# A change to a kernel

A Trainium2 kernel in raw Bass. Each change is traced through the code before it is run; then its result is given, and at the end why.

## The inputs

From the reference program:

~~~python
D_MODEL = 1024
BATCH = 1
SEQ = 1024
DEPTH = 1
N_META = 16
D_MIX = D_MODEL
LRU_WIDTH = D_MIX // 2
LRU_HEADS = 8
LRU_HEAD_DIM = LRU_WIDTH // LRU_HEADS
LRU_CONV = 4
LRU_C = 8.0
MLA_HEADS = 8
QK_NOPE = 64
QK_ROPE = 32
QK_DIM = QK_NOPE + QK_ROPE
V_DIM = (D_MIX - LRU_WIDTH) // MLA_HEADS
Q_LORA = 256
KV_LORA = 128
ROPE_THETA = 10000.0
Q_BLOCK = 128
D_FF = 2816
FFN_CONV = 3
EPS = 1e-6
NEG_INF = -1e30
IN_COLS = 2 * LRU_WIDTH + Q_LORA + KV_LORA + QK_ROPE
kernel_name = "hymba_rglru_mla_convglu_encoder"
_drawn_inputs = setup_inputs
def setup_inputs(seed: int = 0) -> dict:
    key = jax.random.key(seed)
    ks = jax.random.split(key, 32)
    f32 = jnp.float32
    def nrm(k, shape, fan_in):
        return jax.random.normal(k, shape, f32) * (fan_in ** -0.5)
    def gain(k, shape):
        return 1.0 + 0.02 * jax.random.normal(k, shape, f32)
    L = DEPTH
    a0 = jax.random.uniform(ks[10], (L, 2, LRU_WIDTH), f32, 0.9, 0.999)
    return {
        "x": jax.random.normal(ks[0], (BATCH, SEQ, D_MODEL), f32),
        "meta_tokens": jax.random.normal(ks[1], (N_META, D_MODEL), f32),
        "norm_mix_g": gain(ks[2], (L, D_MODEL)),
        "w_in": nrm(ks[3], (L, D_MODEL, IN_COLS), D_MODEL),
        "conv_lru_w": nrm(ks[4], (L, LRU_CONV, LRU_WIDTH), LRU_CONV),
        "conv_lru_b": 0.01 * jax.random.normal(ks[5], (L, LRU_WIDTH), f32),
        "lru_w_a": nrm(ks[6], (L, 2, LRU_HEADS, LRU_HEAD_DIM, LRU_HEAD_DIM), LRU_HEAD_DIM),
        "lru_b_a": 0.1 * jax.random.normal(ks[7], (L, 2, LRU_WIDTH), f32),
        "lru_w_x": nrm(ks[8], (L, 2, LRU_HEADS, LRU_HEAD_DIM, LRU_HEAD_DIM), LRU_HEAD_DIM),
        "lru_b_x": 0.1 * jax.random.normal(ks[9], (L, 2, LRU_WIDTH), f32),
        "lru_lambda": jnp.log(a0) - jnp.log1p(-a0),
        "lru_gate_g": gain(ks[11], (L, LRU_WIDTH)),
        "q_latent_g": gain(ks[12], (L, Q_LORA)),
        "w_uq": nrm(ks[13], (L, Q_LORA, MLA_HEADS * QK_DIM), Q_LORA),
        "kv_latent_g": gain(ks[14], (L, KV_LORA)),
        "w_ukv": nrm(ks[15], (L, KV_LORA, MLA_HEADS * (QK_NOPE + V_DIM)), KV_LORA),
        "q_norm_g": gain(ks[16], (L, QK_DIM)),
        "k_norm_g": gain(ks[17], (L, QK_DIM)),
        "mla_out_g": gain(ks[18], (L, MLA_HEADS * V_DIM)),
        "w_out": nrm(ks[19], (L, D_MIX, D_MODEL), D_MIX),
        "norm_ffn_g": gain(ks[20], (L, D_MODEL)),
        "w_ffn_up": nrm(ks[21], (L, D_MODEL, 2 * D_FF), D_MODEL),
        "conv_ffn_w": nrm(ks[22], (L, FFN_CONV, D_FF), FFN_CONV),
        "conv_ffn_b": 0.01 * jax.random.normal(ks[23], (L, D_FF), f32),
        "w_ffn_down": nrm(ks[24], (L, D_FF, D_MODEL), D_FF),
    }
def setup_inputs(seed=0):
    import zlib
    import numpy as np
    out = dict(_drawn_inputs(seed))
    spreads = {}
    factors = {'lru_b_a': 4.846,
     'lru_b_x': 3.138,
     'lru_gate_g': 5.191,
     'q_latent_g': 5.53,
     'kv_latent_g': 3.043,
     'q_norm_g': 5.045,
     'k_norm_g': 5.48,
     'mla_out_g': 5.512,
     'norm_ffn_g': 5.176,
     'conv_ffn_b': 8.0}
    for name, (base, spread) in spreads.items():
        noise = np.random.default_rng([zlib.crc32(name.encode()), seed]).standard_normal(out[name].shape)
        drawn = base * np.exp(spread * noise) if base else spread * noise
        out[name] = __import__('jax').numpy.asarray(drawn.astype(out[name].dtype))
    for name, factor in factors.items():
        out[name] = (out[name] * factor).astype(out[name].dtype)
    return out
~~~

## The kernel

This version passes the check below. Parts that the changes do not touch are left out, as marked.

~~~python
from contextlib import ExitStack
import numpy as np
import concourse.bass as bass
from concourse import mybir
F32 = mybir.dt.float32
F32R = mybir.dt.float32r
ACT = mybir.ActivationFunctionType
ALU = mybir.AluOpType
AX = mybir.AxisListType
P = 128
D = 1024
KD = D // P
META = 16
SEQ = 1024
T = META + SEQ
XT = SEQ // P
NT = XT + 1
LRU = 512
LF = LRU // P
# ... lines 20 to 22 left out
NOPE, ROPE = 64, 32
# ... lines 24 to 27 left out
NFF = FF // P
# ... lines 29 to 62 left out
def split_products(nc, out, w_h, w_l, x_h, x_l, first, last):
    nc.tensor.matmul(out, w_h, x_h, start=first, stop=False)
    nc.tensor.matmul(out, w_h, x_l, start=False, stop=False)
    return nc.tensor.matmul(out, w_l, x_h, start=False, stop=last)
M_SMALL = 0
M_YL = 1400
M_A = M_YL + LF * T
# ... lines 70 to 93 left out
M_LRU = M_XC1 + T
# ... lines 95 to 102 left out
def front_phase(nc, place, con, yl, qk, v, bank, dram, sem):
# ... lines 104 to 113 left out
    A, X, W = ([place(f"lru_{name}{d}", M_LRU + T * (3 * d + i), (T,)) for d in range(2)]
# ... lines 115 to 144 left out
    half = ROPE // 2
# ... lines 146 to 150 left out
        return LOAD_CH if (kind, f) in (("x", 0), ("c", 0)) else CH
# ... lines 152 to 175 left out
    def wait_read(eng, u):
        if u in act_reads:
            eng.wait_ge(sem["read_act"], act_reads.index(u) + 1)
        else:
            eng.wait_ge(sem["read_dve"], dve_reads.index(u) + 1)
    def last_user(b, n):
        return next((units[m] for m in range(n - 1, -1, -1) if bank_no[m] == b), None)
    LOADS = [(META, 0)] + [(P, META + P * i) for i in range(XT)]
# ... lines 184 to 205 left out
    with nc.Block() as block:
        @block.sync
        def _(sp):
            def load_x(j):
                if j == 0:
                    sp.dma_start(x_meta[0:META], dram["meta_tm"]).then_inc(sem["x_meta_in"], 16)
# ... lines 212 to 214 left out
                sp.dma_start(x_sb[(j - 1) % 4], dram["x_tm"][P * j - P:P * j, :]).then_inc(sem["xt_in"][(j - 1) % 4], 16)
            def load_w(n):
                if n >= 3:
                    wait_tile(sp, tiles[n - 3])
                if tiles[n][0] == "k":
                    sp.dma_start(w_raw[n % 3][:, :, 0:ROPE], dram["w_k"]).then_inc(sem["w_in"][n % 3], 16)
                else:
                    m = n if n < 7 else n - 1
                    sp.dma_start(w_raw[n % 3], dram["w_in"][m]).then_inc(sem["w_in"][n % 3], 16)
            def load_gw(f):
                if f:
                    wait_tile(sp, ("G", f - 1))
                sp.dma_start(gw_raw, dram["gate_w"][f]).then_inc(sem["gw_in"], 16)
            sp.dma_start(par, dram["par"]).then_inc(sem["par_in"], 16)
            sp.dma_start(ident, dram["ident"]).then_inc(sem["ident_in"], 16)
            load_x(0)
            load_x(1)
            sp.dma_start(mix_g, dram["mix_g"].unsqueeze(0).broadcast_to([P, D])).then_inc(sem["mix_g_in"], 16)
# ... lines 233 to 241 left out
            for name in ("gqk", "rope_c", "rope_s"):
                sp.dma_start(con[name], dram[name]).then_inc(sem["con_in"], 16)
# ... lines 244 to 258 left out
            sp.dma_start(uq_raw, dram["w_uq"].rearrange("(k p) n -> p k n", p=P)).then_inc(sem["uq_in"], 16)
            sp.dma_start(ukv_raw, dram["w_ukv"]).then_inc(sem["ukv_in"], 16)
        @block.gpsimd
        def _(pool):
# ... lines 263 to 303 left out
        def _(act):
# ... lines 305 to 312 left out
            def square_x(j):
                n, _ = LOADS[j]
# ... lines 315 to 319 left out
            def std_x(j):
                n, _ = LOADS[j]
# ... lines 322 to 359 left out
            def decay(f, between):
# ... lines 361 to 364 left out
                for d in range(2):
                    nc.scalar.activation(W[d], A[d], ACT.Tanh, bias=p2[d], scale=p2[d]).then_inc(sem["w_tanh"], 1)
# ... lines 367 to 370 left out
                for d in range(2):
                    nc.scalar.activation(A[d], A[d], ACT.Exp, bias=n4[d], scale=n4[d]).then_inc(sem["a_exp"], 1)
# ... lines 373 to 478 left out
        def _(dve):
# ... lines 480 to 488 left out
            def var_x(j):
                n, _ = LOADS[j]
# ... lines 491 to 493 left out
            def scale_x(j):
                n, _ = LOADS[j]
# ... lines 496 to 528 left out
            def low_c(k, c):
                c0, cn = chunk(("c", k, c))
                g = col("q_g", k) if k < 2 else col("kv_g", 0)
                dve.wait_ge(sem["c_hi"], c_units.index(("c", k, c)) + 1)
# ... lines 533 to 556 left out
            def recurrence(f):
# ... lines 558 to 569 left out
                nc.vector.tensor_tensor(yl[:, f, :], yl[:, f, :], W[1], ALU.add).then_inc(sem["lru_sum"], 1)
            def gate_out(f):
                dve.wait_ge(sem["lru_sum"], f + 1)
                wait_read(dve, ("g", f, 2))
                nc.vector.tensor_tensor(yl[:, f, :], yl[:, f, :], gel, ALU.mult).then_inc(sem["y_lru"], 1)
# ... lines 575 to 664 left out
            def sum_q(i):
                st = stat[0:rows(i), i % 2]
                dve.wait_ge(sem["q_squares"], i + 1)
                nc.vector.tensor_reduce(st[:, 16:24], qsq[0:rows(i)], AX.X, ALU.add).then_inc(sem["q_summed"], 1)
            def sum_k(i):
                st = stat[0:rows(i), i % 2]
                dve.wait_ge(sem["k_squares"], i + 1)
                nc.vector.tensor_reduce(st[:, 24:32], ksq[0:rows(i)], AX.X, ALU.add).then_inc(sem["k_summed"], 1)
# ... lines 673 to 710 left out
        def _(pe):
# ... lines 712 to 718 left out
            def transpose_x(j):
                n, _ = LOADS[j]
# ... lines 721 to 740 left out
            def gate_products(f):
                pe.wait_ge(sem["gw_lo"], f + 1)
                pe.wait_ge(sem["xc_lo"], f + 1)
                for u in units_of("G", f):
                    _, _, d, w, c = u
# ... lines 746 to 808 left out
M_YM = M_2
M_ATT = M_YM + (KD // 2) * (SEQ + 2)
SLOTS = NT
STACK = 80
PAIRS = XT // 2
NB = 7
PC = NB * (KD // 2) * P
M_XH = M_YL
M_H = M_XH + PAIRS * PC
M_R1 = M_H + XT * D
M_XL = M_YM + (KD // 2) * (SEQ + 2) - 2 * PC
M_R2 = M_XL + PAIRS * PC
M_WO = M_R1
# ... lines 822 to 829 left out
def attention_out_phase(nc, place, con, qk, v, yl, ym, res_t, x_h, x_l, up_raw, s_h, s_l, halo, bank, dram, sem):
# ... lines 831 to 848 left out
    x_one = place("x_one", M_ATT + 2 * T, (T,))[QK:QK + 2]
    x_all = place("x_all", M_ATT + 4 * T + 2 * T, (T,))[QK:QK + NX]
    x_row = place("x_row", M_ATT + 2 * T, (T,), parts=NX)
    M_Z = at
    assert M_Z % 8 == 0
# ... lines 854 to 857 left out
    def s_ps(g):
        return bank(2 * (g % 2), 2)
    o_ps = bank(4, 2)
# ... lines 861 to 867 left out
    def side_jobs(h, s):
        places = [None] * 4
        for plan, head in [(PREPARE, h + 1), (META_QUERIES, h), (LRU_SUMS, h)]:
            if 0 <= head < HEADS and not (plan is META_QUERIES and h != END) and not (plan is LRU_SUMS and h != END - 2):
                for i, kind in enumerate(plan.get(s, NONE)):
                    if kind:
                        assert places[i] is None
# ... lines 875 to 878 left out
    number = {j: n for n, j in enumerate(jobs)}
# ... lines 880 to 882 left out
    def side_of(j):
        n = number[j]
        return bank([6, 7, 0, 1, 2, 3][n % 6] if n < first else 6 + (n - first) % 2, 1)
# ... lines 886 to 890 left out
    def hi_upto(j):
        return sum(HIGH.get(i[0], 0) for i in jobs[:number[j]])
# ... lines 893 to 895 left out
    gain = {w: con["par"][0:QK, COLS["qk_g"] + i:COLS["qk_g"] + i + 1] for i, w in enumerate("qk")}
# ... lines 897 to 902 left out
    def y_of(h):
        return ym[half_of(h), h // 2, 0:SEQ]
# ... lines 905 to 907 left out
    def recip_row(eng, h):
# ... lines 909 to 911 left out
        eng.dma_start(dram["recip"].rearrange("(a b) -> a b", b=XT), rs).then_inc(sem["recip_row"], 16)
        eng.wait_ge(sem["recip_row"], 16 * (h + 1))
        if h:
            eng.wait_ge(sem["y_mul"], h)
# ... lines 916 to 923 stand in the diff
    raw0 = [place(f"wo_raw0{b}", at + half * b, (half,)) for b in range(3)] + [place("wo_raw07", M_ATT, (half,))]
    at += 3 * half
    y_sq2 = place("y_sq2", M_ATT + 4 * T, (SEQ + 2,))
    yl_h = [place(f"yl_h{b}", at + half * b, (LF, P), F32R) for b in range(2)]; at += 2 * half
    yl_l = [place(f"yl_l{b}", (M_QK, M_WO + KD * half)[b], (LF, P), F32R) for b in range(2)]
# ... lines 929 to 935 stand in the diff
    y_l = [place(f"y_l{b}", at + 2048 * b + 1024, (KD, P), F32R) for b in range(2)]; at += 4096
    hn = [place(f"hn{b}", at + D * b, (D,)) for b in range(2)]; at += 2 * D
    tb = [place(f"tok_sum{b}", at + half * b, (half,)) for b in range(3)]; at += 3 * half
    fg = place("ffn_g", at, (D,)); at += D
# ... lines 940 to 946 stand in the diff
    r_y, ss2, r2 = [stat[:, NT * w:NT * w + NT] for w in range(2)], stat[:, 32:32 + NT], stat[:, 48:48 + NT]
    def out_rows(i):
        return P if i < XT else 2
    def sum_cols(w, i):
        if w:
            return ym_cols(i)
        return slice(2 + P * i, 2 + P * i + P) if i < XT else slice(0, 2)
    def yl_cols(i):
        return slice(META + P * i, META + P * i + P) if i < XT else slice(META - 2, META)
# ... lines 956 to 994 stand in the diff
        return hn[t % 2]
    def hn_source(n):
        p, name = divmod(n, NB)[0], BLOCKS[n % NB]
        a, b = hn
        return {"b11": a[:, 0:half], "b21": a[:, half:], "b22": b[:, half:], "t1": tb[0], "t3": b[:, 0:half],
# ... lines 1000 to 1003 left out
    def block_ps(n):
        return bank(4 + n % 4)
    NBLK = PAIRS * NB
    def blocks_in(t):
        if t < 2:
            return []
        if t > NT - 1:
            return list(range(NBLK - 5, NBLK))
        p, odd = divmod(t - 2, 2)
        if odd:
            return [NB * p + j for j in (2, 3, 4, 5)]
        return ([NB * p - 1] if p else []) + [NB * p, NB * p + 1]
    with nc.Block() as block:
        @block.sync
        def _(sp):
            for h in range(HEADS):
                if h == END:
                    sp.wait_ge(sem["ysum"], 4)
                    for k in range(4):
                        sp.dma_start(raw_of(k), dram["w_out"][P * k:P * k + P, 0:half]).then_inc(sem["wo_a"][k], 16)
# ... lines 1024 to 1028 left out
                if h == END:
                    sp.wait_ge(sem["side_done"], number[("tm", END)] + 1)
                    for i in range(4):
                        sp.dma_start(res_t[:, i, :], dram["x_tm"][P * i:P * i + P, :]).then_inc(sem["res_a"], 16)
                if h:
                    recip_row(sp, h - 1)
            for i in range(4, XT):
                sp.dma_start(res_t[:, i, :], dram["x_tm"][P * i:P * i + P, :]).then_inc(sem["res_b"], 16)
            sp.wait_ge(sem["s_done"], SLOTS * END)
            for k in range(LF, KD):
# ... lines 1039 to 1056 stand in the diff
            def settle(ins):
                sets[0] += 1
                ins.then_inc(sem["b_set"], 1)
# ... lines 1060 to 1068 left out
            for kind, j in ORDER:
                pieces = y_pieces(kind, j)
                for m, (y, high, low_part) in enumerate(pieces):
                    pool.wait_ge(sem["y_hi"], y_count(kind, j) - len(pieces) + m + 1)
                    nc.gpsimd.tensor_tensor(low_part, y, f32(high), ALU.subtract).then_inc(sem["y_lo"], 1)
        @block.scalar
        def _(act):
            def job(j):
# ... lines 1077 to 1106 left out
                      .then_inc(sem["side_read_act"], 1)
                    return
                else:
# ... lines 1110 to 1118 stand in the diff
                k = m % KD
# ... lines 1120 to 1126 stand in the diff
                nc.scalar.activation(sq, y, ACT.Square).then_inc(sem["ysq"], 1)
            def std_y(w):
                act.wait_ge(sem["y_var"], 2 * w + 1)
# ... lines 1130 to 1133 left out
            def out_jobs(h, s):
                if 1 <= h <= LF and s == 0:
                    if h >= 3:
                        act.wait_ge(sem["ysum"], h - 2)
                    square(y_sum if h == 1 else y_sq, yl[:, h - 1, META - 2:])
                if (h, s) == (END - 2, 3):
                    std_y(0)
                if (h, s) == (END - 2, 2):
                    act.wait_ge(sem["side_done"], number[("ys", END - 2)] + 1)
                    act.wait_ge(sem["y_mul"], 4)
                    square(y_sum[:, 0:SEQ], ym[:, 0, 0:SEQ])
                if (h, s) == (END - 2, 4):
                    act.wait_ge(sem["ysum"], 3)
                    square(y_sq[:, 0:SEQ], ym[:, 1, 0:SEQ])
                if h == END - 1 and s >= 5:
                    split_w(s - 5)
                if (h, s) == (END, 1):
                    split_y("L", 0)
                if (h, s) == (END, 2):
                    act.wait_ge(sem["wo_lo"], 4)
                if (h, s) == (END, 3):
                    act.wait_ge(sem["y_mul"], 6)
                    square(y_sq2[:, 0:SEQ], ym[:, 2, 0:SEQ])
                if h == END and s in (2, 4, 5, 7, 8):
                    split_y("L", {2: 1, 4: 2, 5: 3, 7: 4, 8: 5}[s])
# ... lines 1159 to 1192 left out
            for m in range(LF, KD):
                split_w(m)
            split_y("L", 6)
            split_y("L", 7)
# ... lines 1197 to 1219 stand in the diff
                    act.wait_ge(sem["tok_sum"], 4 * p + 4)
                nc.scalar.activation(hn_of(t)[0:n], res(i)[0:n], ACT.Square, accum_out=ss2[0:n, t:t + 1]).then_inc(sem["h_sq"], 1)
            def std_h(t):
                n = out_rows(second[t])
                act.wait_ge(sem["h_var"], t + 1)
                nc.scalar.activation(ss2[0:n, t:t + 1], ss2[0:n, t:t + 1], ACT.Sqrt).then_inc(sem["h_std"], 1)
# ... lines 1226 to 1238 stand in the diff
                square_h(t)
                for n in blocks[1:1 if t == NT - 2 else 3]:
                    high_h(n)
                std_h(t)
                for n in blocks[1 if t == NT - 2 else 3:]:
                    high_h(n)
                if t == 1:
                    act.wait_ge(sem["up_in"][0], 16)
                    nc.scalar.activation(s_h[0], up_raw[:, 0].rearrange("p (k n) -> p k n", k=4), ACT.Copy)\
                      .then_inc(sem["up_hi"], 1)
            act.wait_ge(sem["halo_t"], 1)
            nc.scalar.activation(halo, bank(0)[:, 0:2 * KD].rearrange("p (k n) -> p k n", n=2)[:, :, 1], ACT.Copy)\
              .then_inc(sem["halo_in"], 1)
        @block.vector
        def _(dve):
# ... lines 1254 to 1264 left out
            def split_w(m):
                k = m % KD
                g = par[:, COLS["out_g"] + k:COLS["out_g"] + k + 1]
                dve.wait_ge(sem["wo_hi"], m + 1)
                if m == KD:
                    dve.wait_ge(sem["wo_mm"], XT + 1)
                nc.vector.scalar_tensor_tensor(out=wo(m // KD, k)[1], in0=raw_of(m), scalar=g,
                                               in1=f32(wo(m // KD, k)[0]), op0=ALU.mult, op1=ALU.subtract)\
                  .then_inc(sem["wo_lo"], 1)
            def sum_y(n, squares, sq, k):
                dve.wait_ge(sem["ysq"], squares)
                if n > 1:
                    dve.wait_ge(sem["ysum"], n - 1)
                w = SEQ if n > 3 else SEQ + 2
                nc.vector.tensor_tensor(y_sum[:, 0:w], y_sum[:, 0:w], sq[:, 0:w], ALU.add).then_inc(sem["ysum"], 1)
            def add(u, ps, w, i, c):
                n = out_rows(i)
                cs = slice(half * c, half * c + half)
                nc.vector.scalar_tensor_tensor(out=res(i)[0:n, cs], in0=ps[0:n], scalar=r_y[w][0:n, i:i + 1],
                                               in1=res(i)[0:n, cs], op0=ALU.mult, op1=ALU.add).then_inc(sem["h_done"], 1)
            def add_lru(j):
                dve.wait_ge(sem["wo_mm"], j + 1)
# ... lines 1287 to 1291 left out
            def out_jobs(h, s):
# ... lines 1293 to 1298 left out
                if h == END and s == 0:
                    split_w(0)
                    split_w(1)
                if h == END and s == 1:
                    split_w(2)
                    split_w(3)
                if (h, s) == (END, 4):
                    sum_y(5, 7, y_sq2, 2)
                if (h, s) == (HEADS, 1):
                    split_w(4)
                    split_w(5)
                    add_lru(4)
            def job(j):
# ... lines 1312 to 1329 left out
                elif kind == "am":
                    s3 = side[:, 0:XT * META].rearrange("p (i n) -> p i n", n=META)
                    link(nc.vector.tensor_reduce(mx3[:, 2 * XT:3 * XT], s3, AX.X, ALU.max))
                    wait_read(dve, ("a15", h))
                    ins = nc.vector.tensor_reduce(mx_all, mx3.rearrange("p (c t) -> p t c", c=3), AX.X, ALU.max)
# ... lines 1335 to 1340 left out
                elif kind == "xo":
                    link(nc.vector.tensor_tensor(x_v[0:VD, 1, :], side[0:VD, 0:2 * NX], x_v[0:VD, 0, :], ALU.add))
                    x4 = x_v[0:VD, 1, :].rearrange("p (h w c) -> p h w c", w=2, c=2)
                    for o in range(2):
                        ins = nc.vector.tensor_tensor(ym[VD * o:VD * o + VD, :, SEQ:SEQ + 2], x4[:, o::2, 0],
# ... lines 1346 to 1351 left out
            for h, s in steps:
# ... lines 1353 to 1381 left out
                if h >= 1 and s == (4 if h < HEADS else 2):
                    dve.wait_ge(sem["sums_in"], 16 * h)
                    nc.vector.reciprocal(rs, rs).then_inc(sem["sums_recip"], 1)
                    if h == HEADS:
                        split_w(6)
                        split_w(7)
# ... lines 1388 to 1392 left out
                if h == HEADS - 1 and s == 1:
                    dve.wait_ge(sem["x_in"], 16 * HEADS)
                    x_m = x_v[QK:QK + NX, 3, 0:1]
                    link(nc.vector.tensor_reduce(x_m, x_all, AX.X, ALU.max))
                    nc.vector.tensor_scalar(x_m, x_m, -SCALE, None, ALU.mult).then_inc(sem["x_max"], 1)
                if h == HEADS - 1 and s == 3:
                    dve.wait_ge(sem["x_exp"], 1)
                    link(nc.vector.tensor_reduce(x_v[0:NX, 3, 1:2], x_row, AX.X, ALU.add))
                    link(nc.vector.reciprocal(x_v[0:NX, 3, 2:3], x_v[0:NX, 3, 1:2]))
                    nc.vector.tensor_scalar(x_row, x_row, x_v[0:NX, 3, 2:3], None, ALU.mult).then_inc(sem["x_prob"], 1)
                out_jobs(h, s)
# ... lines 1404 to 1431 stand in the diff
                nc.vector.tensor_scalar(ss2[0:n, t:t + 1], ss2[0:n, t:t + 1], 1.0 / D, EPS, ALU.mult, ALU.add)\
                  .then_inc(sem["h_var"], 1)
            def normalise(t):
                i = second[t]
                n = out_rows(i)
# ... lines 1437 to 1440 left out
            def token_sums(p):
# ... lines 1442 to 1445 left out
                nc.vector.tensor_tensor(tb[0], b[:, 0:half], a[:, 0:half], ALU.subtract).then_inc(sem["tok_sum"], 1)
                dve.wait_ge(sem["tok_sum"], 4 * p + 1)
                nc.vector.tensor_tensor(b[:, 0:half], b[:, half:], b[:, 0:half], ALU.subtract).then_inc(sem["tok_sum"], 1)
                nc.vector.tensor_tensor(tb[1], b[:, half:], tb[0], ALU.subtract).then_inc(sem["tok_sum"], 1)
                dve.wait_ge(sem["tok_sum"], 4 * p + 3)
                nc.vector.tensor_tensor(tb[2], a[:, half:], tb[1], ALU.subtract).then_inc(sem["tok_sum"], 1)
            def low_h(n):
                dve.wait_ge(sem["hn_hi"], n + 1)
# ... lines 1454 to 1469 stand in the diff
                if t % 2:
                    token_sums(t // 2)
                for n in blocks[3 if early == 2 else 1:]:
                    low_h(n)
                if t == 1:
                    dve.wait_ge(sem["up_hi"], 1)
                    nc.vector.tensor_tensor(s_l[0], up_raw[:, 0].rearrange("p (k n) -> p k n", k=4), f32(s_h[0]),
                                            ALU.subtract).then_inc(sem["up_lo"], 1)
        @block.tensor
        def _(pe):
            def tile_of(i):
                return slice(P * i, P * i + P) if i < XT else slice(SEQ, T)
            def job(j):
# ... lines 1483 to 1506 left out
                elif kind == "ys":
                    pe.wait_ge(sem["ysum"], 3)
                    ins = sums_y(0, side)
# ... lines 1510 to 1530 left out
            def meta_pv(m):
                side = side_of(("xo", HEADS - 1))
                if m == 0:
                    wait_read(pe, ("xt", HEADS - 1))
                    pe.wait_ge(sem["h_done"], 2)
# ... lines 1536 to 1540 left out
            def sums_y(w, ps):
                for j in range(NT):
                    ins = nc.tensor.matmul(ps[0:out_rows(j), 2 * j:2 * j + 2], y_sum[:, sum_cols(w, j)], ones[:, 0:2],
                                           start=True, stop=True)
                return ins
            def lru_products(j, k):
                if k == 0:
                    pe.wait_ge(sem["y_lo"], y_count("L", j))
# ... lines 1549 to 1554 left out
                    else:
                        pe.wait_ge(sem["h_done"], {1: 1, 3: 3, 4: 4, 6: 5, 7: 6}[j])
                if j == 0:
                    pe.wait_ge(sem["wo_lo"], k + 1)
                yh, y_lo = split_of("L", j)
                ins = split_products(nc, lru_bank(j), yh[:, k, :], y_lo[:, k, :], *wo(0, k), k == 0, k == LF - 1)
                if k == LF - 1:
                    ins.then_inc(sem["wo_mm"], 1)
# ... lines 1563 to 1615 left out
                    if 0 <= g - 2 < G:
                        pv(g - 2, c)
                    place_job(h, s, js, 2 + c)
# ... lines 1619 to 1647 stand in the diff
                    pe.wait_ge(sem["hn"], 2 * p + (1 if b < 2 else 2))
                else:
                    pe.wait_ge(sem["tok_sum"], 4 * p + b - 2)
# ... lines 1651 to 1679 stand in the diff
            pe.wait_ge(sem["h_done"], 4 * NT)
            for k in range(KD):
                ins = nc.tensor.transpose(bank(0)[:, 2 * k:2 * k + 2], hn_of(NT - 1)[0:2, P * k:P * k + P], ident[0:2, 0:2])
            ins.then_inc(sem["halo_t"], 1)
def ffn_phase(nc, place, con, h, x_h, x_l, up_raw, s_h, s_l, halo, bank, dram, out, sem):
    at = M_R2 + 3072
# ... lines 1686 to 1702 left out
    assert at <= WORDS and M_R1 + 1544 <= M_XL, at
    up_first = [place(f"up_first{e}", M_R2 + 3072 + 2560 + (2 * D + 2 * SEQ) * e + 2 * D, (SEQ,)) for e in range(2)]
# ... lines 1705 to 1707 left out
    GROUPS = NFF // 2
    NU = 2 * XT
    raw = [up_raw[:, b].rearrange("p (k n) -> p k n", k=4) for b in range(4)]
# ... lines 1711 to 1722 left out
    def acc(j, a):
        b = PRODUCTS[j][2]
        return bank(a if b == 0 else b)
# ... lines 1726 to 1745 left out
    def over_groups(eng, first, steady, last):
        first(0)
        with eng.Fori(1, GROUPS - 1) as g:
            steady(g)
        last(GROUPS - 1)
    with nc.Block() as block:
        @block.sync
        def _(sp):
            def load(n, b):
                sp.dma_start(up_raw[:, b], dram["w_up"][bass.ds(n, 1), b].rearrange("o p n -> p (o n)"))\
                  .then_inc(sem["up_in"][b], 16)
# ... lines 1757 to 1778 left out
            for n in range(NU):
                i, c = TILES[n // 2], n % 2
                sp.wait_ge(sem["dn_read"], reads(GROUPS - 1, n + 1))
# ... lines 1782 to 1785 left out
        def _(pool):
# ... lines 1787 to 1793 left out
        def _(act):
# ... lines 1795 to 1798 left out
            def raw_in(b, g, a):
                act.wait_ge(sem["up_in"][b], 32 * g + 16 * a + 16)
# ... lines 1801 to 1839 left out
            def tap(g, m):
                ready(act, "acc_dve", dve_reads(g, 0, E12))
                if m == 0:
                    ready(act, "a_lo", 4 * g)
                    act.wait_ge(sem["halo_mm"], g + 1)
                    for e in range(2):
                        nc.scalar.activation(gs[e][:, 1:2], bank(1)[:, 2 * e:2 * e + 1], ACT.Copy).then_inc(sem["halo_in"], 1)
# ... lines 1847 to 1905 left out
        def _(dve):
# ... lines 1907 to 1917 left out
            def sum_s1(g, a):
                ready(dve, "pr_mm", products(g, a, P5 - 7))
                for b in (A21, A22):
                    dve.wait_ge(sem["up_in"][b], 32 * g + 16 * a + 16)
# ... lines 1922 to 1949 left out
            def halo_part(g, c):
                if c == 0:
                    if not isinstance(g, int) or g:
                        dve.wait_ge(sem["halo_mm"], g)
                    dve.wait_ge(sem["up_in"][A11], 32 * g + 16)
                    dve.wait_ge(sem["up_in"][A21], 32 * g + 16)
                else:
                    dve.wait_ge(sem["up_in"][A12], 32 * g + 16)
                    dve.wait_ge(sem["up_in"][A22], 32 * g + 16)
                blocks = up_raw.rearrange("p (m c) n -> p m c n", c=2)[:, :, c, :]
# ... lines 1960 to 1992 left out
            def add_down(g, n):
# ... lines 1994 to 1998 left out
                nc.vector.tensor_tensor(r, bank(4 + n % 4), r, ALU.add).then_inc(sem["dn_read"], 1)
# ... lines 2000 to 2081 left out
        def _(pe):
# ... lines 2083 to 2158 left out
def build(nc, dram, out):
    with ExitStack() as ctx:
        place = Place(nc)
        con = constants(place)
        sem = {n: ctx.enter_context(nc.semaphore(n)) for n in SEMS}
        sem["xt_in"] = [ctx.enter_context(nc.semaphore(f"xt_in{b}")) for b in range(4)]
        sem["wo_a"] = [ctx.enter_context(nc.semaphore(f"wo_a{b}")) for b in range(4)]
        sem["wo_in"] = [ctx.enter_context(nc.semaphore(f"wo_in{b}")) for b in range(4)]
        sem["up_in"] = [ctx.enter_context(nc.semaphore(f"up_in{b}")) for b in range(4)]
# ... lines 2168 to 2170 left out
        def bank(b, n=1):
            return all_banks[:, 512 * b:512 * (b + n)]
        yl = place("y_lru", M_YL, (LF, T))
        qk = place("qk", M_QK, (NT, 2 * HEADS * QK))
        v = place("v", M_V, (NT, HEADS * VW), F32R)
        front_phase(nc, place, con, yl, qk, v, bank, dram, sem)
        ym = place("y_mla", M_YM, (KD // 2, SEQ + 2))
        h = place("h", M_H, (XT, D))
        x_h, x_l, up_raw, s_h, s_l = norm_maps(place)
        halo = place("halo", con["late"], (KD,))
        attention_out_phase(nc, place, con, qk, v, yl, ym, h, x_h, x_l, up_raw, s_h, s_l, halo, bank, dram, sem)
        ffn_phase(nc, place, con, h, x_h, x_l, up_raw, s_h, s_l, halo, bank, dram, out, sem)
# ... lines 2183 to 2231 left out
def kernel(**inputs):
# ... lines 2233 to 2235 left out
    arrays, dram = {}, {}
    for name, a in _pack(inputs).items():
        arrays[f"in_{name}"] = a
        dram[name] = nc.dram_tensor(f"in_{name}", a.shape, mybir.dt.from_np(a.dtype), kind="ExternalInput").ap()
    dram["recip"] = nc.dram_tensor("recip", (SEQ,), F32, kind="Internal").ap()
# ... lines 2241 to 2244 left out
~~~

## The check

Each version is built for the chip and then run in the instruction-level simulator with its race detector on. The run must end, and the outputs must be finite and agree with the reference within bounds. A version can fail by a data race, a semaphore race, a deadlock, NaN or inf, wrong values, a read of memory that it has not written, or a refusal by the build. The simulator fills memory that was never written with NaN and refuses most reads of bytes that still belong to an earlier tile.

## Change 1, to the kernel above

~~~diff
--- before.py
+++ after.py
@@ -916,8 +916,12 @@
         eng.dma_start(rb, dram["recip"].unsqueeze(0).broadcast_to([VD, SEQ])).then_inc(sem["recip_in"], 16)
     half = D // 2
     wo_l1 = place("wo_l1", M_WO, (KD, half), F32R)
-    wo_h0 = [place("wo_h0_lru", M_WO, (LF, half), F32R), place("wo_h0_mla", M_A, (LF, half), F32R)]
-    wo_l0 = [place("wo_l0_lru", M_WO + LF * half, (LF, half), F32R), place("wo_l0_mla", M_A + LF * half, (LF, half), F32R)]
+    wo_h0 = [place(f"wo_h0{k}", M_WO + half * k, (half,), F32R) for k in range(LF)] +\
+            [place(f"wo_h0{LF + k}", M_A + half * k, (half,), F32R) for k in range(LF)]
+    wo_l0 = [place(f"wo_l0{k}", M_WO + half * (LF + k), (half,), F32R) for k in range(LF)] +\
+            [place(f"wo_l0{LF}", M_A + half * LF, (half,), F32R)] +\
+            [place(f"wo_l0{LF + k}", M_R2 + half * k, (half,), F32R) for k in range(1, LF)]
+    assert M_A + half * (LF + 1) <= M_XH + 2 * PC
     at = M_Z
     y_sum = place("y_sum", at, (SEQ + 2,)); at += 1032
     y_sq = place("y_sq", at, (SEQ + 2,))
@@ -929,7 +933,7 @@
     raw03 = place("wo_raw03", at - half, (half,))
     y_sqx = place("y_sqx", M_QK + half, (LF, 2))
     assert at <= WORDS and M_WO + (KD + 1) * half <= M_2 and M_QK + half + 8 <= M_H
-    raw1 = [place(f"wo_raw1{b}", M_ATT + (T if b < 2 else 3 * T) + half * (b % 2), (half,)) for b in range(4)]
+    raw1 = [place(f"wo_raw1{b}", M_ATT + (1, 3, 5, 6)[b // 2] * T + half * (b % 2), (half,)) for b in range(KD)]
     at = M_R2 + 3072
     wo_h1 = place("wo_h1", at, (KD, half), F32R); at += KD * half
     y_h = [place(f"y_h{b}", at + 2048 * b, (KD, P), F32R) for b in range(2)]
@@ -940,7 +944,7 @@
     hm = place("h_meta", at, (D,), parts=2); at += D
     assert at <= WORDS
     def wo(c, k):
-        return (wo_h1[:, k, :], wo_l1[:, k, :]) if c else (wo_h0[k // LF][:, k % LF, :], wo_l0[k // LF][:, k % LF, :])
+        return (wo_h1[:, k, :], wo_l1[:, k, :]) if c else (wo_h0[k], wo_l0[k])
     ymeta_h, ymeta_l = (place(f"y_meta_{n}", con["late"] + 304 + 16 * b, (KD, 2), F32R) for b, n in enumerate("hl"))
     par, ones = con["par"], con["ones"]
     stat = con["stat"].rearrange("p a b -> p (a b)")
@@ -956,39 +960,37 @@
     def ym_cols(i):
         return slice(P * i, P * i + P) if i < XT else slice(SEQ, SEQ + 2)
     second = [i for p in range(PAIRS - 1, -1, -1) for i in (p, p + PAIRS)] + [XT]
-    ORDER = [("L", j) for j in range(XT)] + [("X", 0)] + [("M", j) for j in range(XT)] +\
-            [("P", j) for j in range(XT)]
+    ORDER = [("L", j) for j in range(XT)] + [("X", 0)] + [("T", t) for t in range(XT)]
+    GROUPS = [("M", 0), ("M", 1), ("A", 0), ("B", 0), ("A", 1), ("B", 1)]
+    for t in range(2, NT):
+        GROUPS += {6: [("M", 6), ("M", 7), ("M", XT)], 7: [], XT: []}.get(t, [("M", t)]) + [("A", t), ("B", t)]
     def y_count(kind, j):
         n = ORDER.index((kind, j)) + 1
-        return n + len([1 for k, _ in ORDER[:n] if k in "XP"])
-    Y_ALL = y_count("P", XT - 1)
-    FIRST = 2 * XT + 2
+        return n + len([1 for k, _ in ORDER[:n] if k in "XT"])
+    def upto(kind, t):
+        return XT + 1 + GROUPS.index((kind, t)) + 1
+    Y_ALL = y_count("T", XT - 1)
+    ALL = XT + 1 + len(GROUPS)
     def split_of(kind, j):
         if kind == "L":
             return yl_h[j % 2], yl_l[j % 2]
         if kind == "X" or j == XT:
             return ymeta_h, ymeta_l
-        if kind == "M":
-            return y_h[j % 2][:, LF:, :], y_l[j % 2][:, LF:, :]
         return y_h[j % 2], y_l[j % 2]
     def y_pieces(kind, j):
-        i = second[j] if kind == "P" else XT if kind == "X" else j
+        i = {"L": j, "X": XT, "T": second[j]}[kind]
         n = out_rows(i)
         yh, y_lo = split_of(kind, j)
         if kind == "L":
             return [(yl[:, :, yl_cols(i)], yh[:, :, 0:n], y_lo[:, :, 0:n])]
-        if kind == "M":
-            return [(ym[:, :, ym_cols(i)], yh[:, :, 0:n], y_lo[:, :, 0:n])]
-        return [(yl[:, :, yl_cols(i)], yh[:, 0:LF, 0:n], y_lo[:, 0:LF, 0:n]),
-                (ym[:, :, ym_cols(i)], yh[:, LF:, 0:n], y_lo[:, LF:, 0:n])]
+        return [(ym[:, :, ym_cols(i)], yh[:, LF:, 0:n], y_lo[:, LF:, 0:n]),
+                (yl[:, :, yl_cols(i)], yh[:, 0:LF, 0:n], y_lo[:, 0:LF, 0:n])]
     side_x, side_y = side_of(("xt", END)), side_of(("xo", END))
     L_SLOT = {3: 0, 4: 1, 6: 2, 7: 3}
     def lru_bank(j):
         return side_y if j in (0, 1, 5, 7) else side_x
-    def pair_of(u):
-        return 2 * (u % 2)
     def raw_of(m):
-        return raw03 if m == 3 else raw0[m % 4] if m < KD else raw1[m % 4]
+        return raw03 if m == 3 else raw0[m % 4] if m < KD else raw1[m - KD]
     def res(i):
         return res_t[:, i, :] if i < XT else hm
     def hn_of(t):
@@ -1039,18 +1041,20 @@
                 sp.wait_ge(sem["wo_lo"], k - LF + 1)
                 sp.dma_start(raw0[k % 4], dram["w_out"][P * k:P * k + P, 0:half]).then_inc(sem["wo_a"][k % 4], 16)
             sp.wait_ge(sem["s_done"], G)
-            for k in range(4):
+            for k in range(LF):
                 sp.dma_start(raw1[k], dram["w_out"][P * k:P * k + P, half:]).then_inc(sem["wo_in"][k], 16)
             recip_row(sp, END)
             sp.wait_ge(sem["wo_mm"], XT)
             sp.wait_ge(sem["wo_lo"], KD)
+            for k in range(LF, KD):
+                sp.dma_start(raw1[k], dram["w_out"][P * k:P * k + P, half:]).then_inc(sem["wo_a"][k - LF], 16)
             sp.dma_start(hm, dram["meta_tm"][META - 2:META, :]).then_inc(sem["res_in"], 16)
             sp.dma_start(fg, dram["ffn_g"]).then_inc(sem["res_in"], 16)
-            for b in range(4):
+            sp.wait_ge(sem["wo_lo"], 2 * KD)
+            sp.dma_start(up_raw[:, 0, :], dram["w_up"][0, 0]).then_inc(sem["up_in"][0], 16)
+            sp.wait_ge(sem["wo_mm"], upto("M", XT))
+            for b in range(1, 4):
                 sp.dma_start(up_raw[:, b, :], dram["w_up"][0, b]).then_inc(sem["up_in"][b], 16)
-            for k in range(4, KD):
-                sp.wait_ge(sem["wo_lo"], KD + k - 3)
-                sp.dma_start(raw1[k % 4], dram["w_out"][P * k:P * k + P, half:]).then_inc(sem["wo_in"][k % 4], 16)
         @block.gpsimd
         def _(pool):
             sets = [0]
@@ -1110,9 +1114,8 @@
                     return
                 ins.then_inc(sem["side_hi"], 1)
             def split_y(kind, j):
-                before_it = {"L": j - 1, "M": XT + j, "X": 0, "P": 2 * XT + j + (j > 1)}[kind]
-                if j >= 2 or kind == "P":
-                    act.wait_ge(sem["wo_mm"], before_it)
+                if j >= 2:
+                    act.wait_ge(sem["wo_mm"], j - 1 if kind == "L" else upto("B", j - 2))
                 for y, high, _ in y_pieces(kind, j):
                     nc.scalar.activation(high, y, ACT.Copy).then_inc(sem["y_hi"], 1)
             def split_w(m):
@@ -1120,7 +1123,7 @@
                 if m < KD:
                     act.wait_ge(sem["wo_a"][k % 4], 16 * (k // 4 + 1))
                 else:
-                    act.wait_ge(sem["wo_in"][k % 4], 16 * (k // 4 + 1))
+                    act.wait_ge(sem["wo_in" if k < LF else "wo_a"][k % LF], 16 if k < LF else 48)
                 g = par[:, COLS["out_g"] + k:COLS["out_g"] + k + 1]
                 nc.scalar.activation(wo(m // KD, k)[0], raw_of(m), ACT.Copy, scale=g).then_inc(sem["wo_hi"], 1)
             def square(sq, y):
@@ -1197,23 +1200,20 @@
             wait_read(act, ("xo", END))
             split_y("X", 0)
             square(y_sqx, ym[:, :, SEQ:])
+            for k in range(LF):
+                split_w(KD + k)
             act.wait_ge(sem["y_mul"], HEADS)
-            split_y("M", 0)
+            split_y("T", 0)
             act.wait_ge(sem["ysum"], 5)
             square(y_sq2[:, 0:SEQ], ym[:, 3, 0:SEQ])
-            split_y("M", 1)
-            split_w(KD)
-            split_w(KD + 1)
+            split_y("T", 1)
+            for k in range(LF, KD):
+                split_w(KD + k)
             std_y(1)
-            for j in range(2, XT):
-                split_y("M", j)
-                split_w(KD + j)
-            split_y("P", 0)
-            split_y("P", 1)
             def square_h(t):
                 i = second[t]
                 n = out_rows(i)
-                act.wait_ge(sem["h_done"], 2 * (NT + t) + 2)
+                act.wait_ge(sem["h_done"], upto("B", t))
                 if t >= 2:
                     p = t // 2 - 1
                     act.wait_ge(sem["hn_t"], NB * p + (5 if t % 2 else 2))
@@ -1226,13 +1226,14 @@
             def high_h(n):
                 act.wait_ge(sem["hn_t"], n + 1)
                 if n == 0:
-                    act.wait_ge(sem["wo_mm"], FIRST)
+                    act.wait_ge(sem["wo_mm"], XT + 1)
                 if n == 2 * NB:
                     act.wait_ge(sem["y_lo"], Y_ALL)
+                    act.wait_ge(sem["wo_mm"], upto("M", XT))
                 nc.scalar.activation(piece(x_h, n), block_ps(n), ACT.Copy).then_inc(sem["hn_hi"], 1)
             for t in range(NT):
                 if t + 2 < XT:
-                    split_y("P", t + 2)
+                    split_y("T", t + 2)
                 blocks = blocks_in(t + 1)
                 for n in blocks[0:1]:
                     high_h(n)
@@ -1404,28 +1405,22 @@
             add_lru(7)
             sum_y(6, 9, y_sq2, 3)
             nc.vector.tensor_reduce(y_sum[:, SEQ:], y_sqx.rearrange("p k c -> p c k"), AX.X, ALU.add).then_inc(sem["ysum"], 1)
-            split_w(KD)
+            for k in range(LF):
+                split_w(KD + k)
             dve.wait_ge(sem["yss_mm"], 1)
             var_y(1, side_x).then_inc(sem["y_var"], 1)
-            split_w(KD + 1)
+            split_w(KD + LF)
             recip_y(1)
-            dve.wait_ge(sem["h_done"], XT)
-            for j in range(XT):
-                dve.wait_ge(sem["wo_mm"], XT + j + 2)
-                add(j, bank(j % 4), 1, j, 0)
-                if j >= 2:
-                    split_w(KD + j)
+            for k in range(LF + 1, KD):
+                split_w(KD + k)
             dve.wait_ge(sem["res_in"], 32)
-            dve.wait_ge(sem["wo_mm"], FIRST)
-            for w in range(2):
-                add(XT, bank(4 + w), w, XT, 0)
-                dve.wait_ge(sem["h_done"], 2 * XT + w + 1)
-            def add_groups(u):
-                i = second[u - NT]
-                dve.wait_ge(sem["wo_mm"], FIRST + u - NT + 1)
-                for w in range(2):
-                    add(u, bank(pair_of(u) + w), w, i, 1)
-                    dve.wait_ge(sem["h_done"], 2 * u + w + 1)
+            dve.wait_ge(sem["wo_mm"], XT + 1)
+            add(XT, bank(4), 0, XT, 0)
+            def add_group(kind, t):
+                c, w = (0, 1) if kind == "M" else (1, 0) if kind == "A" else (1, 1)
+                dve.wait_ge(sem["wo_mm"], upto(kind, t))
+                dve.wait_ge(sem["h_done"], upto("A", t) if kind == "B" else XT + 1)
+                add(0, bank(GROUPS.index((kind, t)) % 4), w, second[t], c)
             def var_h(t):
                 n = out_rows(second[t])
                 dve.wait_ge(sem["h_sq"], t + 1)
@@ -1454,16 +1449,20 @@
                 if n == 2 * NB:
                     dve.wait_ge(sem["y_lo"], Y_ALL)
                 if n == 3 * NB:
-                    dve.wait_ge(sem["wo_mm"], FIRST + NT)
+                    dve.wait_ge(sem["wo_mm"], ALL)
                 nc.vector.tensor_tensor(piece(x_l, n), block_ps(n), f32(piece(x_h, n)), ALU.subtract)\
                   .then_inc(sem["hn_lo"], 1)
             for t in range(NT):
                 blocks = blocks_in(t + 1)
-                add_groups(NT + t)
+                for kind, u in GROUPS[GROUPS.index(("B", t - 1)) + 1 if t else 0:GROUPS.index(("B", t)) + 1]:
+                    if (kind, u) != ("M", 6):
+                        add_group(kind, u)
                 early = 1 if t == NT - 2 else 2
                 for n in blocks[0:early]:
                     low_h(n)
                 var_h(t)
+                if t == 5:
+                    add_group("M", 6)
                 for n in blocks[early:3 if early == 2 else 1]:
                     low_h(n)
                 normalise(t)
@@ -1619,29 +1618,11 @@
             for j in range(4, XT):
                 for k in range(LF):
                     lru_products(j, k)
-            def meta_products(w):
-                for k in range(LF * w, LF * w + LF):
-                    ins = split_products(nc, bank(4 + w)[0:2], ymeta_h[:, k, :], ymeta_l[:, k, :], *wo(0, k),
-                                         k % LF == 0, k % LF == LF - 1)
-                ins.then_inc(sem["wo_mm"], 1)
             pe.wait_ge(sem["y_lo"], y_count("X", 0))
             pe.wait_ge(sem["o_read"], HEADS)
-            meta_products(0)
-            for j in range(XT):
-                pe.wait_ge(sem["y_lo"], y_count("M", j))
-                if j >= 4:
-                    pe.wait_ge(sem["h_done"], XT + j - 3)
-                yh, y_lo = split_of("M", j)
-                for k in range(LF):
-                    if j == 0:
-                        pe.wait_ge(sem["wo_lo"], LF + k + 1)
-                    ins = split_products(nc, bank(j % 4), yh[:, k, :], y_lo[:, k, :], *wo(0, LF + k), k == 0, k == LF - 1)
-                ins.then_inc(sem["wo_mm"], 1)
-                if j == 0:
-                    pe.wait_ge(sem["ysum"], 7)
-                    pe.wait_ge(sem["h_done"], 7)
-                    sums_y(1, side_x).then_inc(sem["yss_mm"], 1)
-            meta_products(1)
+            for k in range(LF):
+                ins = split_products(nc, bank(4)[0:2], ymeta_h[:, k, :], ymeta_l[:, k, :], *wo(0, k), k == 0, k == LF - 1)
+            ins.then_inc(sem["wo_mm"], 1)
             def transpose_block(n):
                 p, b = divmod(n, NB)
                 if BLOCKS[b][0] == "b":
@@ -1651,29 +1632,33 @@
                 if n >= 4:
                     pe.wait_ge(sem["hn_lo"], n - 3)
                 else:
-                    pe.wait_ge(sem["h_done"], 2 * NT)
+                    pe.wait_ge(sem["h_done"], XT + 1)
                 x = hn_source(n)
                 for k in range(4):
                     ins = nc.tensor.transpose(block_ps(n)[:, P * k:P * k + P], x[:, P * k:P * k + P], ident)
                 ins.then_inc(sem["hn_t"], 1)
-            for t, i in enumerate(second):
-                u = NT + t
-                n = out_rows(i)
-                yh, y_lo = split_of("P", t)
+            for q, (kind, t) in enumerate(GROUPS):
+                n = out_rows(second[t])
+                c, w = (0, 1) if kind == "M" else (1, 0) if kind == "A" else (1, 1)
+                yh, y_lo = split_of("T", t)
                 if t < XT:
-                    pe.wait_ge(sem["y_lo"], y_count("P", t))
-                pe.wait_ge(sem["h_done"], 2 * (u - 1) if t > 1 else 2 * XT - 2 * t)
-                blocks = blocks_in(t)
-                for k in range(KD):
+                    pe.wait_ge(sem["y_lo"], y_count("T", t) - (kind == "M"))
+                if q >= 4:
+                    pe.wait_ge(sem["h_done"], XT + 1 + q - 3)
+                blocks = [] if kind == "M" else blocks_in(t)[2 * w:2 * w + 2]
+                for k in range(LF):
                     if t == 0:
-                        pe.wait_ge(sem["wo_lo"], KD + k + 1)
-                    w = k // LF
-                    ins = split_products(nc, bank(pair_of(u) + w)[0:n], yh[:, k, 0:n], y_lo[:, k, 0:n], *wo(1, k),
-                                         k % LF == 0, k % LF == LF - 1)
-                    if k == KD - 1:
+                        pe.wait_ge(sem["wo_lo"], KD * c + LF * w + k + 1)
+                    ins = split_products(nc, bank(q % 4)[0:n], yh[:, LF * w + k, 0:n], y_lo[:, LF * w + k, 0:n],
+                                         *wo(c, LF * w + k), k == 0, k == LF - 1)
+                    if k == LF - 1:
                         ins.then_inc(sem["wo_mm"], 1)
                     if k % 2 and k // 2 < len(blocks):
                         transpose_block(blocks[k // 2])
+                if q == 0:
+                    pe.wait_ge(sem["ysum"], 7)
+                    pe.wait_ge(sem["h_done"], 7)
+                    sums_y(1, side_x).then_inc(sem["yss_mm"], 1)
             for n in blocks_in(NT):
                 transpose_block(n)
             pe.wait_ge(sem["hn"], NT)
~~~

### Trace

1. Hunks in order.
 - `wo_h0`/`wo_l0` become eight tiles each; `wo_l0[5..7]` move to `M_R2 + half*k`.
 - `raw1` grows from four to eight buffers at T, 3T, 5T, 6T past `M_ATT`.
 - `wo()` is re-indexed.
 - `ORDER`, `GROUPS`, `upto`, `y_pieces` replace the M pass and P pass; `raw_of` changes.
 - Sync queue: `raw1[4..7]` signal `wo_a`; `up_raw` loads move.
 - Scalar: waits in `split_y` and `split_w`, tail order, `square_h` and `high_h` waits.
 - Vector: tail order, `add_group`, the `low_h` limit, the loop with M6 deferred.
 - Tensor: one meta product in bank 4, a single loop over `GROUPS` on banks `q % 4`.

2. Constants: XT=8, NT=9. `GROUPS` by index: M0 0, M1 1, A0 2, B0 3, A1 4, B1 5, M2 6, A2 7, B2 8, and so on by threes to B5 17. Then M6 18, M7 19, M8 20, A6 21, B6 22, A7 23, B7 24, A8 25, B8 26. That is 27 groups. `upto` = 10 + index, `ALL` = 36. `h_done`: 8 LRU adds + 1 meta + 27 = 36, which equals the closing `4 * NT`. `wo_mm`: 8 + 1 + 27 = 36.

3. Do vector adds run in `GROUPS` order, so that `h_done` counts name the right group? t=0 takes M0, M1, A0, B0; t=1 takes A1, B1; t=5 takes M5, A5, B5 and, after `var_h(5)`, M6. t=6 skips M6 and takes M7, M8, A6, B6. M6 stays eighteenth. Order holds.

4. PSUM reuse: `if q >= 4: pe.wait_ge(sem["h_done"], XT + 1 + q - 3)`. For q=4 the value is 10, meaning M0 added, bank 0 free. For q=22 it is 28, M6, bank 2. For q=26 it is 32, B6. Each names group q-4. The block transposes use banks 4 to 7; bank 4 held the meta product, read by the ninth add, and the first four transposes wait `h_done` 9. Bank 6 or 7 as `side_x` is read by `var_y`, ahead of those transposes through `r_y`, the adds and `hn`. No shared bank is left open.

5. Accumulation: each group starts with `k == 0` and ends at `LF - 1` in its own bank. A transpose issued between its products goes to another bank, so it does not touch the group's written bits, which the Trainium skill's PSUM page ties to the bank and quadrant.

6. `y_lo` counts: L gives 8, X gives 10, T0 gives 12. M waits for 11, the `ym` piece now listed first, and reads rows `LF:`. A and B wait for 12. Reuse: `split_y("T", j)` waits `upto("B", j-2)`. T7 waits B5, then serves M7, A7, B7; T6 waits B4. M of the same t always precedes its B, so the buffer is idle. M8 takes the meta pair, already awaited.

7. Deadlock around the triple at t=6. PE: M7 needs M5 added (25), M8 needs A5 (26), A6 needs B5 (27), B6 needs M6 (28). The vector engine at t=5 adds M5, A5, B5, then `low_h(13)`, `low_h(14)`, whose transposes sit in A6; this is reachable. Then `var_h(5)` waits the square, issued after `high_h(13)`. Then M6 is added, releasing B6, which transposes 15 for `low_h(15)`. Scalar `high_h(15)` precedes `std_h(5)`, but `var_h(5)` needs only the square. The chain drains.

8. Other trips. t=1: `low_h(0)` needs A2's transpose; A2 (q=7) needs B0 (13), already added, and `hn` 1 from `normalise(0)`. t=7: `early` = 1; `low_h(21)` waits `wo_mm` 36. B8 needs 32 and block 22 needs `hn_lo` 19, both met before. t=8 adds A8, B8, then blocks 23 to 27. No cycle.

9. Blocks: t=3 gives [2,3,4,5], A takes 2,3 and B 4,5; t=4 gives 6,7 then 8. Order stays 0 to 27.

10. `wo_l1` overlays the LRU halves at `M_WO` (4096 words). Its first write waits `wo_mm` 9, after L products and the meta product, the last readers. M groups read only indices 4 to 7. Closed.

11. `x_h` over `M_A`: pairs 2 and 3 (n below 14) begin 7168 words past `M_YL`; the weights end at 4160 + 2560 = 6720. From n=14, `high_h` waits `Y_ALL` and M8 (30). `x_l` of pair 0 overlaps `wo_l1`; it waits `ALL`. Pair 1 starts at `M_XL` + 3584, at or past `M_2` + 520, above `wo_l1`. Closed.

12. `wo_l0[5..7]` sit 7680 to 9216 words past `M_ATT`. Who used these bytes? The attention layout is left out. On printed lines, `split_w(6)` and `(7)` follow `sums_in` of all heads, so behind the last head's sums. `split_w(5)` follows `wo_hi` 6, issued by scalar after its step loop. A late reader there is not visible.

13. `raw1[4..7]`: loads follow `s_done` G and `wo_lo` 8. `y_sq2` ends at 4T + 1026 = 5186, below 5T = 5200. Buffer 7 ends at 7264, 96 words into `M_R2`, below `wo_l0[5]`. `up_raw[0]` waits `wo_lo` 16, so both readers of `raw1` are done; blocks 1 to 3 wait M8, the last reader of `wo_l0[5..7]`.

14. `wo_a` third use: 48, issued after `wo_lo` 8, so waits for 32 have passed. `wo_in[k]` stays 16. No ambiguous wait.

15. Scalar now writes `wo_h1[0..3]` before `y_mul` HEADS. The last PV is behind `wo_mm` 6, awaited by `split_y("L", 7)`; matmuls complete in order per the Trainium skill's tensor page. Whether another buffer lives there is in left-out lines. `T0`/`T1` write their LRU halves earlier too, beside bytes the MLA halves occupy at that same stage.

16. Residual adds: M follows 9, B follows A of the same rows, and M8 on `hm` follows the meta add. `res_in` 32 precedes the first `hm` read.

17. Forecast: the counts, banks and overlays shown close, with deliberate guards for each moved tile. The riskiest access is `wo_l0[5..7]` in the attention and `up_raw` bytes, closed by `sp.wait_ge(sem["wo_mm"], upto("M", XT))` on the later side, with the earlier side resting partly on unseen placements. A pass is the likelier result; the alternative is a race on those bytes.

Verdict before the run: it passes the check (chance of passing: 77 in 100).

### Result

The version passed the check.

## Why change 1 passed

A near version deadlocked:

~~~text
DeadlockException: Deadlock detected!
simulate(): machine quiescent with 23 timeline(s) still parked — deadlock:
  core 0 I-3730: parked on SemWait { wait: SyncWait { sync_type: semaphore, id: 206, ant_name: Some("hn_t"), wait_mode: sem_ge_imm, wait_value: Some(16), wait_reg: None }, receive_overhead_ns: 8 }
  core 0 I-4713: parked on SemWait { wait: SyncWait { sync_type: semaphore, id: 207, ant_name: Some("hn_hi"), wait_mode: sem_ge_imm, wait_value: Some(16), wait_reg: None }, receive_overhead_ns: 7 }
[cut]
~~~

From that version to this one:

~~~diff
--- before.py
+++ after.py
@@ -1462,9 +1462,9 @@
                     low_h(n)
                 var_h(t)
+                if t == 5:
+                    add_group("M", 6)
                 for n in blocks[early:3 if early == 2 else 1]:
                     low_h(n)
                 normalise(t)
-                if t == 5:
-                    add_group("M", 6)
                 if t % 2:
                     token_sums(t // 2)
~~~

It could most easily have broken at the bank that M6 hands to B6. M6 is group 18 and B6 is group 22, so both use bank 2, and `pe.wait_ge(sem["h_done"], XT + 1 + q - 3)` makes B6 wait for 28, which is M6's add. Block 15 is transposed inside B6, after that wait.

The near version added M6 after `normalise(5)`, behind `low_h(15)`. That closes a ring:
- `low_h(15)` waits `hn_hi` 16.
- `high_h(15)` waits `hn_t` 16.
- That transpose waits for B6's `h_done` 28.
- The add sits behind `low_h(15)` on the vector queue.

The message shows parked waits on exactly `hn_t` 16 and `hn_hi` 16; they are likely those two instructions, and the tensor wait is not among the lines printed.

Here `add_group("M", 6)` stands directly after `var_h(5)`. `var_h(5)` needs only `square_h(5)`, which waits `h_done` 27, `tok_sum` 8 from the token sums at t=3, and transposes issued before B6. `low_h(13)` and `low_h(14)` need A6, which waits 27, B5's add.

The waits come from the code; that VectorE and ScalarE run strict FIFO and matmuls run in program order comes from the Trainium skill's PSUM page.

On a chip. No chip run of this version is shown, and a pass in the simulator leaves that open.

The trace in hindsight. The forecast was right. Step 7 decided it: it found that B6 waits for M6's add at 28, that block 15 lies in B6, and that `var_h(5)` needs only the square. One slip: step 3 says "M6 stays eighteenth"; M6 has index 18, so it is the nineteenth group, and its add is the twenty-eighth `h_done`, as step 4 uses it. The other counts recompute.

Steps 12 and 15 rested on left-out placements; the pass settles for the simulator that no earlier reader of the `wo_l0[5..7]` or `wo_h1` bytes races. Step 11's mapping of pairs to n also rests on the left-out `piece`.

To carry over. When a change reorders drains of PSUM banks shared by several groups, find the group that waits for each drain and check that nothing ahead of that drain on its in-order queue needs work placed behind that wait, transposes interleaved in the group included.
